# Raw Bass ReLU and row-sum kernel: ScalarE per-row elementwise output redirected to a PSUM scratch tensor

A Trainium2 kernel in raw Bass, reviewed for correctness before it was run.

## The reference

~~~python
import numpy as np
def setup_inputs():
    batch, seq, dim = 32, 512, 1024
    return {
        "x": np.random.randn(batch, seq, dim).astype(np.float32),
    }
def reference(x: np.ndarray) -> np.ndarray:
    relu_x = np.maximum(x, 0)
    return np.sum(relu_x, axis=-1).astype(np.float32)
import numpy as _np_drawn
_drawn = setup_inputs
def setup_inputs():
    _np_drawn.random.seed(29391719)
    return _drawn()
~~~

## The kernel before

This version passed the check below.

~~~python
import concourse.bass as bass
from concourse import mybir
P = 128
D = 1024
BIG = 16
NB = 3
REGIONS = [1, 111, 16]
CHUNKS = [[(0, 0, 1), (1, 0, 15)]] + [[(1, 16 * c + 15, 16)] for c in range(6)]
ACT_STEPS = [[16], [7, 9], [7, 9], [7, 9], [4, 5, 7], [3, 4, 5]]
DVE_STEPS = [[16], [7, 4, 5], [7, 4, 5], [7, 4, 5], [4, 5, 7], [3, 4, 5]]
TAIL = [8, 4, 2]
CUT = 912
HEAD = 224
MID = 400
SHARE = 416
def kernel_body(
    nc: bass.Bass,
    x: bass.AP,
    out: bass.AP,
):
    fp32 = mybir.dt.float32
    ALU = mybir.AluOpType
    AF = mybir.ActivationFunctionType
    X = mybir.AxisListType.X
    B, S, _ = x.shape
    J = B * S // P
    NBIG = len(CHUNKS)
    assert BIG * NBIG + sum(TAIL) + 2 == J == sum(REGIONS)
    xr = x.rearrange("b s d -> (b s) d")
    of = out.rearrange("b s -> (b s)")
    start = [sum(REGIONS[:i]) for i in range(len(REGIONS))]
    xv = [
        xr[P * s : P * (s + n), :].rearrange("(p j) d -> p j d", p=P)
        for s, n in zip(start, REGIONS)
    ]
    ov = [of[P * s : P * (s + n)].rearrange("(p j) -> p j", p=P) for s, n in zip(start, REGIONS)]
    buf = nc.alloc_sbuf_tensor("buf", [P, NB, BIG, D], fp32)
    w = D - CUT
    seam = nc.alloc_sbuf_tensor("seam", [P, 2 + w + HEAD + 3], fp32)
    res = nc.alloc_sbuf_tensor("res", [P, J], fp32)
    turned = nc.alloc_sbuf_tensor("turned", [P, 32], fp32)
    n_in = NBIG + len(TAIL) + 3
    s_in = [nc.alloc_semaphore(f"s_in{i}") for i in range(n_in)]
    s_act = nc.alloc_semaphore("s_act")
    s_dve = nc.alloc_semaphore("s_dve")
    s_fact = nc.alloc_semaphore("s_fact")
    s_fdve = nc.alloc_semaphore("s_fdve")
    s_half = nc.alloc_semaphore("s_half")
    s_seam = nc.alloc_semaphore("s_seam")
    s_last = nc.alloc_semaphore("s_last")
    s_turn = nc.alloc_semaphore("s_turn")
    s_store = nc.alloc_semaphore("s_store")
    s_out = nc.alloc_semaphore("s_out")
    sp, act, dve = nc.sync, nc.scalar, nc.vector
    NTWO = len(ACT_STEPS)
    done = [sum(map(len, DVE_STEPS[: c + 1])) for c in range(NTWO)]
    tb = NBIG % NB
    code = nc.main_func.blocks[0].instructions
    arrival = next(
        i
        for i, ins in enumerate(code)
        if ins.engine == mybir.EngineType.SP and type(ins).__name__ == "InstDrain"
    )
    for c in range(NBIG + 1):
        if c >= NB:
            sp.wait_ge(s_dve, done[c - NB])
        if c < NBIG:
            i = 0
            for g, j, n in CHUNKS[c]:
                sp.dma_start(
                    out=buf[:, c % NB, i : i + n, :], in_=xv[g][:, j : j + n, :]
                ).then_inc(s_in[c], 16)
                i += n
                if c == 0:
                    code.insert(arrival, code.pop())
                    arrival += 1
    r = 0
    tail = []
    for i, n in enumerate(TAIL):
        sp.dma_start(out=buf[:, tb, r : r + n, :], in_=xv[-1][:, r : r + n, :]).then_inc(
            s_in[NBIG + i], 16
        )
        tail.append((r, n, s_in[NBIG + i]))
        r += n
    rows = xv[-1].rearrange("p j d -> p (j d)")[:, r * D : (r + 2) * D]
    flat = buf[:, tb, r : r + 2, :].rearrange("p j d -> p (j d)")
    first, second, third = [(0, CUT), (D + MID, 2 * D), (D + HEAD, D + MID)]
    for k, (lo, hi) in enumerate((first, second, third)):
        sp.dma_start(out=flat[:, lo:hi], in_=rows[:, lo:hi]).then_inc(
            s_in[NBIG + len(TAIL) + k], 16
        )
    sp.dma_start(out=seam[:, 2 : 2 + w + HEAD], in_=rows[:, CUT : D + HEAD]).then_inc(s_seam, 16)
    sp.wait_ge(s_turn, 1)
    sp.dma_start(
        out=of[0:P].rearrange("(k q) -> k q", q=32), in_=turned[0:P:32, 0:32]
    ).then_inc(s_store, 16)
    sp.wait_ge(s_fact, 1)
    sp.wait_ge(s_fdve, 1)
    sp.wait_ge(s_in[-1], 16)
    sp.dma_start(out=ov[1][:, :], in_=res[:, start[1] : start[2]]).then_inc(s_store, 16)
    def on_act(t, acc):
        return act.activation(t, t, AF.Relu, accum_out=acc)
    def on_dve(t, acc):
        return dve.tensor_scalar(
            out=t, in0=t, scalar1=0.0, scalar2=None, op0=ALU.max, op1=ALU.add, accum_out=acc
        )
    def row(c, i):
        return buf[:, c % NB, i, :], res[:, c * BIG + i : c * BIG + i + 1]
    k = 0
    for c in range(NTWO):
        alone = BIG - sum(ACT_STEPS[c])
        act.wait_ge(s_in[c], 16 * len(CHUNKS[c]))
        r = 0
        ready = []
        for n in ACT_STEPS[c]:
            t = buf[:, c % NB, r : r + n, :]
            act.activation(t, t, AF.Relu).then_inc(s_act, 1)
            k += 1
            ready += [k] * n
            r += n
        for i in range(BIG - alone // 2, BIG):
            on_act(*row(c, i))
        if alone:
            dve.wait_ge(s_in[c], 16 * len(CHUNKS[c]))
            for i in range(BIG - alone, BIG - alone // 2):
                on_dve(*row(c, i))
        r = seen = 0
        for n in DVE_STEPS[c]:
            if ready[r + n - 1] > seen:
                seen = ready[r + n - 1]
                dve.wait_ge(s_act, seen)
            dve.tensor_reduce(
                out=res[:, c * BIG + r : c * BIG + r + n],
                in_=buf[:, c % NB, r : r + n, :],
                axis=X,
                op=ALU.add,
            ).then_inc(s_dve, 1)
            r += n
        if c == 1:
            dve.wait_ge(s_dve, done[c])
            dve.transpose(out=turned[:, :], in_=res[:, 0:32]).then_inc(s_turn, 1)
    j0 = NBIG * BIG
    for c in range(NTWO, NBIG):
        act.wait_ge(s_in[c], 16 * len(CHUNKS[c]))
        dve.wait_ge(s_in[c], 16 * len(CHUNKS[c]))
        for i in range(BIG):
            ins = (on_act if i % 2 else on_dve)(*row(c, i))
            if i >= BIG - 2:
                ins.then_inc(s_fact if i % 2 else s_fdve, 1)
    for r, n, s in tail:
        act.wait_ge(s, 16)
        dve.wait_ge(s, 16)
        for i in range(r, r + n):
            f = on_act if (i - r) % 2 else on_dve
            f(buf[:, tb, i, :], res[:, j0 + i : j0 + i + 1])
    lo, hi = first
    act.wait_ge(s_in[-3], 16)
    dve.wait_ge(s_in[-3], 16)
    on_act(flat[:, lo : CUT // 2], seam[:, 0:1]).then_inc(s_half, 1)
    on_dve(flat[:, CUT // 2 : hi], seam[:, 1:2]).then_inc(s_half, 1)
    k = 2 + w
    lo, hi = second
    act.wait_ge(s_in[-2], 16)
    on_act(flat[:, lo : lo + SHARE], seam[:, k + HEAD : k + HEAD + 1]).then_inc(s_seam, 1)
    dve.wait_ge(s_in[-2], 16)
    on_dve(flat[:, lo + SHARE : hi], seam[:, k + HEAD + 1 : k + HEAD + 2]).then_inc(s_seam, 1)
    lo, hi = third
    dve.wait_ge(s_in[-1], 16)
    on_dve(flat[:, lo:hi], seam[:, k + HEAD + 2 : k + HEAD + 3]).then_inc(s_seam, 1)
    act.wait_ge(s_seam, 16 + 3)
    act.wait_ge(s_half, 2)
    on_act(seam[:, 0:k], res[:, J - 2 : J - 1]).then_inc(s_last, 1)
    dve.wait_ge(s_seam, 16 + 3)
    on_dve(seam[:, k : k + HEAD + 3], res[:, J - 1 : J]).then_inc(s_last, 1)
    sp.wait_ge(s_last, 2)
    sp.dma_start(out=ov[-1][:, :], in_=res[:, start[-1] : J]).then_inc(s_out, 16)
    sp.wait_ge(s_store, 16 * (len(REGIONS) - 1))
    sp.wait_ge(s_out, 16)
_INS = ['x']
_OUTS = [((32, 512), 'float32')]
def kernel(**inputs):
    import numpy as _np
    import concourse.bacc as _bacc
    from concourse import mybir as _mybir
    from concourse.bass_utils import run_bass_kernel_spmd as _run
    nc = _bacc.Bacc("TRN2", target_bir_lowering=False, num_devices=1)
    arrays, args = {}, []
    for name in _INS:
        a = _np.ascontiguousarray(inputs[name])
        if a.dtype.kind in "iu":
            a = a.astype(_np.int64)
        arrays[f"in_{name}_dram"] = a
        args.append(nc.dram_tensor(f"in_{name}_dram", a.shape, _mybir.dt.from_np(a.dtype), kind="ExternalInput").ap())
    for i, (shape, dtype) in enumerate(_OUTS):
        dt = _mybir.dt.from_np(_np.dtype(dtype))
        args.append(nc.dram_tensor(f"out_{i}_dram", shape, dt, kind="ExternalOutput").ap())
    kernel_body(nc, *args)
    r = _run(nc, [arrays], core_ids=[0])
    got = tuple(r.results[0][f"out_{i}_dram"] for i in range(len(_OUTS)))
    return got[0]
~~~

## The change

The kernel streams 16384 rows of 1024 floats through SBUF, applies ReLU and sums each row, sharing the work between ScalarE and VectorE. For rows that ScalarE handles alone, only the accumulator output matters. The change therefore sends the elementwise result to a PSUM scratch tensor, `spill`, instead of back over the input. ScalarE sits closer to PSUM, so this should lower the fixed cost of each short activation, above all in the tail.

~~~diff
--- before.py
+++ after.py
@@ -38,8 +38,9 @@
     w = D - CUT
     seam = nc.alloc_sbuf_tensor("seam", [P, 2 + w + HEAD + 3], fp32)
     res = nc.alloc_sbuf_tensor("res", [P, J], fp32)
     turned = nc.alloc_sbuf_tensor("turned", [P, 32], fp32)
+    spill = nc.alloc_psum_tensor("spill", [P, D], fp32)
     n_in = NBIG + len(TAIL) + 3
     s_in = [nc.alloc_semaphore(f"s_in{i}") for i in range(n_in)]
     s_act = nc.alloc_semaphore("s_act")
     s_dve = nc.alloc_semaphore("s_dve")
@@ -98,9 +99,9 @@
     sp.wait_ge(s_fdve, 1)
     sp.wait_ge(s_in[-1], 16)
     sp.dma_start(out=ov[1][:, :], in_=res[:, start[1] : start[2]]).then_inc(s_store, 16)
     def on_act(t, acc):
-        return act.activation(t, t, AF.Relu, accum_out=acc)
+        return act.activation(spill[:, : t.shape[-1]], t, AF.Relu, accum_out=acc)
     def on_dve(t, acc):
         return dve.tensor_scalar(
             out=t, in0=t, scalar1=0.0, scalar2=None, op0=ALU.max, op1=ALU.add, accum_out=acc
         )
~~~

## The check

The check is the build for the chip, then a run in the instruction-level simulator with its race detector on. The run must end, and the outputs must be finite and agree with the reference within bounds. The ways it can end:

A. it passes
B. a data race: two accesses to the same memory (SBUF, PSUM or DRAM) that nothing orders, a PSUM bank conflict among them
C. a semaphore race: a wait that different increments can meet, or an increment or clear that is not ordered with a wait and can change what the wait sees
D. deadlock or hang: instructions wait on each other for ever, whether the build finds the cycle, the simulator stops, or the run times out
E. NaN or inf turns up in an output or on the way
F. wrong values: finite, but they differ from the reference by more than the check allows
G. a read of memory that was never written or still holds another tile's data, or an access out of bounds
H. the build refuses the kernel: no space, an operand or instruction that the hardware rules do not allow, or a check of the builder such as low-precision accumulation
I. the chip stops the program with an error

## The review, before the run

**Repeated writes to `spill` (least trusted).** Every `on_act` call now writes `spill[:, : t.shape[-1]]` from column 0.
- The calls are 2 in chunk 5, 8 in chunk 6, 4+2+1 in the tail, then the 456-column, 416-column and 114-column pieces. That makes 20 writes to overlapping bytes, all on ScalarE.
- Before the change each call wrote its own `t`, so no two unordered ScalarE instructions shared output bytes.
- Within chunk 6 the calls follow each other with no wait. The only increment, `ins.then_inc(s_fact if i % 2 else s_fdve, 1)`, goes to SP.
- The waits between tail groups, such as `act.wait_ge(s, 16)`, are on input DMAs and say nothing about an earlier activation having finished.
- Only the last call, after `act.wait_ge(s_seam, 16 + 3)` and `act.wait_ge(s_half, 2)`, waits on earlier ScalarE completions.

Nothing reads `spill`, and ScalarE is a strict FIFO, so values cannot suffer. The question is whether the race detector takes program order on one engine as enough for write after write.
- The kernel waits for its own engine before a read after write: `dve.wait_ge(s_dve, done[c])` stands before the transpose. Program order is thus not treated as completion before the next start. The Trainium skill's ScalarE page also says back-to-back ACTIVATEs overlap by about 93 ns.
- On the other side, the passing version stores `res` after `s_fact` from the last row alone. Completion in order is therefore accepted, and a detector that places writes at completion would accept these too.
- No line of the code closes this point.

**PSUM bank conflicts.** `spill` is 4 KiB per partition, or two banks. VectorE, TensorE and DMA never touch PSUM here, so no two engines meet in a bank.

**Build rules.** The output is fp32, which satisfies the 4-byte write rule on the Trainium skill's PSUM page. The widest write is 1024 columns over two adjacent banks. The one-bank limit is for matmul, and ScalarE's listed PSUM maximum is 4K elements. Input and output shapes match: `[P, 1024]`, `[P, 456]`, `[P, 416]`, `[P, 114]`.

**Lost in-place result.** `on_act` no longer stores the ReLU into `buf` or `seam`. No later instruction reads those elements: the `tensor_reduce` calls cover only rows handled by the separate `act.activation(t, t, AF.Relu)`, which is unchanged. Row sums come from `accum_out`. Safe.

**Seam sums.** The partial sums in `seam[:, 0:2]` and the last three columns are ReLU sums, hence nonnegative. A second ReLU leaves them unchanged. The final ScalarE call covers 2+112 columns and VectorE covers 224+3. Correct.

**Semaphores.** No count changes. `s_seam` reaches 16 from the DMA plus 3 from compute. `s_half` and `s_last` each reach 2. `s_store` reaches 32. `s_turn`, `s_fact` and `s_fdve` each reach 1. No hang.

**Buffer reuse.** SP waits for `done[c - NB]` before reloading a slot. Slot 1 is reloaded for the tail after `done[4]`, and chunk 4 has no solo rows. Chunks 5 and 6 are never overwritten. Unaffected.

**Startup move.** `code.insert(arrival, code.pop())` moves only chunk 0's DMAs, and the PSUM allocation should add no instruction ahead of them. Unaffected.

**Uninitialised reads and numerics.** `spill` is never read. fp32 accumulation is as before.

The doubtful place is the unguarded write after write on `spill`. The first pair would be the two solo ScalarE rows of chunk 5, both covering all 1024 columns.

Chances: A 0.43, B 0.48, C 0.01, D 0.01, E 0.01, F 0.01, G 0.01, H 0.03, I 0.01.

Forecast: B

## The result

The version failed with a data race.

~~~text
RaceCondition: Single-core race (core 0)
WRITE(spill) without proper synchronization with prior op WRITE(spill) which is Activation instruction #14, but this WRITE is only synchronized with Activation instructions through #5.
Prior Instruction I-119 : ACT Activation out=[dt.float32@spill_set:[[1024, 128], [1, 1024]], dt.float32@res_set+94:[[128, 128], [1, 1]]] in=[dt.float32@buf_set+47104:[[49152, 128], [1, 1024]], 0, 1, 0] func=ActivationFunctionType.Relu 
Current Instruction I-120 : ACT Activation out=[dt.float32@spill_set:[[1024, 128], [1, 1024]], dt.float32@res_set+95:[[128, 128], [1, 1]]] in=[dt.float32@buf_set+48128:[[49152, 128], [1, 1024]], 0, 1, 0] func=ActivationFunctionType.Relu 
~~~

## The repair

A later version passed the same check. Against the failing version:

~~~diff
--- before.py
+++ after.py
@@ -39,7 +39,7 @@
     seam = nc.alloc_sbuf_tensor("seam", [P, 2 + w + HEAD + 3], fp32)
     res = nc.alloc_sbuf_tensor("res", [P, J], fp32)
     turned = nc.alloc_sbuf_tensor("turned", [P, 32], fp32)
-    spill = nc.alloc_psum_tensor("spill", [P, D], fp32)
+    aside = nc.alloc_psum_tensor("aside", [P, 4 * D], fp32)
     n_in = NBIG + len(TAIL) + 3
     s_in = [nc.alloc_semaphore(f"s_in{i}") for i in range(n_in)]
     s_act = nc.alloc_semaphore("s_act")
@@ -99,11 +99,17 @@
     sp.wait_ge(s_fdve, 1)
     sp.wait_ge(s_in[-1], 16)
     sp.dma_start(out=ov[1][:, :], in_=res[:, start[1] : start[2]]).then_inc(s_store, 16)
-    def on_act(t, acc):
-        return act.activation(spill[:, : t.shape[-1]], t, AF.Relu, accum_out=acc)
-    def on_dve(t, acc):
+    def on_act(t, acc, to=None):
+        return act.activation(t if to is None else to, t, AF.Relu, accum_out=acc)
+    def on_dve(t, acc, to=None):
         return dve.tensor_scalar(
-            out=t, in0=t, scalar1=0.0, scalar2=None, op0=ALU.max, op1=ALU.add, accum_out=acc
+            out=t if to is None else to,
+            in0=t,
+            scalar1=0.0,
+            scalar2=None,
+            op0=ALU.max,
+            op1=ALU.add,
+            accum_out=acc,
         )
     def row(c, i):
         return buf[:, c % NB, i, :], res[:, c * BIG + i : c * BIG + i + 1]
@@ -148,21 +154,27 @@
             ins = (on_act if i % 2 else on_dve)(*row(c, i))
             if i >= BIG - 2:
                 ins.then_inc(s_fact if i % 2 else s_fdve, 1)
+    aside_rows = [aside[:, i * D : (i + 1) * D] for i in range(1, 4)]
     for r, n, s in tail:
         act.wait_ge(s, 16)
         dve.wait_ge(s, 16)
         for i in range(r, r + n):
-            f = on_act if (i - r) % 2 else on_dve
-            f(buf[:, tb, i, :], res[:, j0 + i : j0 + i + 1])
+            t, acc = buf[:, tb, i, :], res[:, j0 + i : j0 + i + 1]
+            if (i - r) % 2:
+                on_act(t, acc, aside_rows.pop(0) if i >= sum(TAIL) - 5 else None)
+            else:
+                on_dve(t, acc)
     lo, hi = first
     act.wait_ge(s_in[-3], 16)
     dve.wait_ge(s_in[-3], 16)
-    on_act(flat[:, lo : CUT // 2], seam[:, 0:1]).then_inc(s_half, 1)
+    on_act(flat[:, lo : CUT // 2], seam[:, 0:1], aside[:, 0 : CUT // 2]).then_inc(s_half, 1)
     on_dve(flat[:, CUT // 2 : hi], seam[:, 1:2]).then_inc(s_half, 1)
     k = 2 + w
     lo, hi = second
     act.wait_ge(s_in[-2], 16)
-    on_act(flat[:, lo : lo + SHARE], seam[:, k + HEAD : k + HEAD + 1]).then_inc(s_seam, 1)
+    on_act(
+        flat[:, lo : lo + SHARE], seam[:, k + HEAD : k + HEAD + 1], aside[:, 512 : 512 + SHARE]
+    ).then_inc(s_seam, 1)
     dve.wait_ge(s_in[-2], 16)
     on_dve(flat[:, lo + SHARE : hi], seam[:, k + HEAD + 1 : k + HEAD + 2]).then_inc(s_seam, 1)
     lo, hi = third
@@ -170,7 +182,7 @@
     on_dve(flat[:, lo:hi], seam[:, k + HEAD + 2 : k + HEAD + 3]).then_inc(s_seam, 1)
     act.wait_ge(s_seam, 16 + 3)
     act.wait_ge(s_half, 2)
-    on_act(seam[:, 0:k], res[:, J - 2 : J - 1]).then_inc(s_last, 1)
+    on_act(seam[:, 0:k], res[:, J - 2 : J - 1], aside[:, 1024 : 1024 + k]).then_inc(s_last, 1)
     dve.wait_ge(s_seam, 16 + 3)
     on_dve(seam[:, k : k + HEAD + 3], res[:, J - 1 : J]).then_inc(s_last, 1)
     sp.wait_ge(s_last, 2)
~~~

## Which parts matter

Each of these was run through the same check:

- only the part of the repair at lines 102 to 106 (from `def on_act(t, acc):`) of the failing version: passed the check

## Why

**The fault.** `return act.activation(spill[:, : t.shape[-1]], t, AF.Relu, accum_out=acc)` sends the elementwise output of every `on_act` call to columns starting at 0 of one tensor. Before the change each call wrote its own `t`. The change therefore makes consecutive ScalarE instructions write the same bytes, and it adds no wait between them.

**Which pair.** The message names `res_set+94` and `res_set+95`. With `res[:, c * BIG + i : c * BIG + i + 1]`, these are c = 5, i = 14 and i = 15. For chunk 5, `ACT_STEPS` sums to 12, so `alone` is 4 and the loop `for i in range(BIG - alone // 2, BIG):` runs over 14 and 15. The input offset agrees: 47104 is 46 × 1024, and 46 is slot 2 (5 % 3) times 16, plus 14. These are the first two writes to `spill` in the kernel, and both cover all 1024 columns.

**Why "#14".** The step activations number 1 + 2 + 2 + 2 + 3 + 3 = 13 over chunks 0 to 5. Row 94 is the fourteenth ScalarE activation.

**Why "through #5".** ScalarE's latest wait is `act.wait_ge(s_in[c], 16 * len(CHUNKS[c]))` for c = 5.
- SP issued that DMA after `sp.wait_ge(s_dve, done[c - NB])`, with `done[2]` = 1 + 3 + 3 = 7.
- VectorE's seventh reduce is the last of chunk 2, and it followed `dve.wait_ge(s_act, seen)` with `seen` = 5.
- ScalarE thus knows of its own completions up to activation 5.

Activation 15, the second write to `spill`, would need 14. The detector does not count program order on ScalarE as that knowledge.

**What the repair does.** The run of the `def on_act` / `def on_dve` part alone passed. In that version no caller passes `to`, so `t if to is None else to` yields `t`. Every call is in place again and `spill` is never written. This removes the shared destination, so it is a cure, but it also gives up the PSUM output. No caller passes `to` to `on_dve`, in either version.

The rest of the repair is not needed to pass. It brings PSUM back for chosen calls, each with its own place apart from one overlap:
- The tail rows i = 9, 11 and 13 take `aside` columns 1024 to 4095 through `aside_rows.pop(0)`.
- The two long pieces take columns 0 to 455 and 512 to 927.
- The solo rows of chunks 5 and 6, and ScalarE's tail rows 1, 3, 5 and 7, stay in place.

One overlap remains. The last call writes `aside[:, 1024 : 1024 + k]`, inside the place of row i = 9. It stands after `act.wait_ge(s_half, 2)` and `act.wait_ge(s_seam, 16 + 3)`. These need the increments of both ScalarE long pieces, which come later in the stream than row 9. That overlap is ordered.

**Not settled.** The message shows only this one pair. Whether each later pair on `spill` would also be reported was not run. Keeping one shared `spill` with a semaphore wait between calls was not run either.

## On a chip

Probably only the checker objects: no line reads `spill`, all its writers are ScalarE instructions, and the sums go to separate `accum_out` columns. The Trainium skill's PSUM page gives the hardware error for a PSUM bank for two different engines, or for two TensorE writes from different row tiles, and here only ScalarE touches `spill`. This rests on the code and that page; no chip run is shown.

## The review in hindsight

The review was right. The deciding step was to list the 20 writes that now share column 0 and to ask what orders each pair. It named the two solo rows of chunk 5, which are the pair in the message.

It left the detector's rule as open, at 0.48 against 0.43, with "No line of the code closes this point." Its two observations fit together better than it allowed. A wait on a later ScalarE increment covers earlier ScalarE writes, which is why the `res` store passed. With no such wait, program order alone did not cover the write after write in the message, and `dve.wait_ge(s_dve, done[c])` before the transpose fits the same rule for a read after write.

One step was too broad: it said that the waits between tail groups, being on input DMAs, "say nothing about an earlier activation having finished". They do say something, through SP's wait on `s_dve` and VectorE's wait on `s_act`. Followed with numbers, the chain for chunk 5 reaches activation 5. For the tail, `done[4]` reaches activation 10. Both fall short of 14, the first write to `spill`, so the conclusion held. Working that out would have predicted the "#5" in the message.

## What to carry to other kernels

When a per-call output is redirected to one scratch tensor, treat every pair of calls as a write after write, even if all run on ScalarE and nothing reads the scratch. This race detector wanted a semaphore path back to the earlier write, an explicit drain between the calls, or separate bytes for each call. To find what an engine knows of its own past where no explicit drain stands between, follow the waits it has passed so far through the other engines' waits, and compare the highest instruction count they reach with the earlier writer's. In-place output had given each call its own bytes, so check what separation is lost when it is removed.
